# A change to a kernel

A Trainium2 kernel in raw Bass. Each change is traced through the code before it is run; then its result is given, and at the end why.

## The inputs

From the reference program:

~~~python
D_MODEL = 1024
BATCH = 1
SEQ = 256
DEPTH = 1
DEC_BATCH = 8
DEC_SEQ = 1
PAST_LEN = 2048
PAGE_SIZE = 128
D_MIX = D_MODEL
DA = D_MIX // 2
H_A = 8
BH = DA // H_A
DB = D_MIX - DA
H_B = 4
DV = DB // H_B
DK = DV // 2
GATE_RANK = 16
GATE_TAU = 16.0
GLA_CHUNK = 64
CONV_W = 4
C_RG = 8.0
IN_COLS = 2 * DA + 2 * H_B * DK + 2 * DB + GATE_RANK
N_EXPERTS = 32
TOP_K = 4
D_FF = D_MODEL
SWIGLU_ALPHA = 1.702
SWIGLU_LIMIT = 7.0
MOE_BLOCK = 128
N_META = 16
EPS = 1e-6
kernel_name = 'hymba_rglru_gla_moe_step'
_drawn_inputs = setup_inputs
def setup_inputs(seed: int = 0) -> dict:
    key = jax.random.key(seed)
    ks = iter(jax.random.split(key, 40))
    nrm = lambda shape, scale: scale * jax.random.normal(next(ks), shape, jnp.float32)
    a_base = jax.random.uniform(next(ks), (DEPTH, DA), jnp.float32, 0.9, 0.999) ** (1.0 / C_RG)
    lam = jnp.log(a_base) - jnp.log1p(-a_base)
    return {
        'x_prompt': nrm((BATCH, SEQ, D_MODEL), 1.0),
        'x_sample': nrm((DEC_BATCH, DEC_SEQ, D_MODEL), 1.0),
        'state_conv': nrm((DEPTH, DEC_BATCH, CONV_W - 1, DA), 1.0),
        'state_lru': nrm((DEPTH, DEC_BATCH, DA), 0.5),
        'state_gla': nrm((DEPTH, DEC_BATCH, H_B, DK, DV), 0.5),
        'meta': nrm((N_META, D_MODEL), 1.0),
        'g_mix': 1.0 + nrm((DEPTH, D_MODEL), 0.02),
        'w_in': nrm((DEPTH, D_MODEL, IN_COLS), D_MODEL ** -0.5),
        'conv_w': nrm((DEPTH, CONV_W, DA), CONV_W ** -0.5),
        'conv_b': nrm((DEPTH, DA), 0.02),
        'w_rg_a': nrm((DEPTH, H_A, BH, BH), BH ** -0.5),
        'b_rg_a': nrm((DEPTH, DA), 0.02),
        'w_rg_x': nrm((DEPTH, H_A, BH, BH), BH ** -0.5),
        'b_rg_x': nrm((DEPTH, DA), 0.02),
        'lam': lam,
        'gn_a': 1.0 + nrm((DEPTH, DA), 0.02),
        'w_gate_up': nrm((DEPTH, GATE_RANK, H_B * DK), GATE_RANK ** -0.5),
        'b_gate': nrm((DEPTH, H_B * DK), 0.1),
        'gn_b': 1.0 + nrm((DEPTH, DV), 0.02),
        'w_out': nrm((DEPTH, D_MIX, D_MODEL), D_MIX ** -0.5),
        'g_ffn': 1.0 + nrm((DEPTH, D_MODEL), 0.02),
        'w_router': nrm((DEPTH, D_MODEL, N_EXPERTS), D_MODEL ** -0.5),
        'b_router': nrm((DEPTH, N_EXPERTS), 0.01),
        'w_gu': nrm((DEPTH, N_EXPERTS, D_MODEL, 2 * D_FF), D_MODEL ** -0.5),
        'b_gu': nrm((DEPTH, N_EXPERTS, 2 * D_FF), 0.02),
        'w_down': nrm((DEPTH, N_EXPERTS, D_FF, D_MODEL), D_FF ** -0.5),
        'b_down': nrm((DEPTH, N_EXPERTS, D_MODEL), 0.02),
        'g_final': 1.0 + nrm((D_MODEL,), 0.02),
    }
def setup_inputs(seed=0):
    import zlib
    import numpy as np
    out = dict(_drawn_inputs(seed))
    spreads = {}
    factors = {'b_rg_a': 5.676, 'b_rg_x': 4.087, 'b_gu': 6.325, 'b_down': 7.29, 'g_final': 3.073}
    for name, (base, spread) in spreads.items():
        noise = np.random.default_rng([zlib.crc32(name.encode()), seed]).standard_normal(out[name].shape)
        drawn = base * np.exp(spread * noise) if base else spread * noise
        out[name] = __import__('jax').numpy.asarray(drawn.astype(out[name].dtype))
    for name, factor in factors.items():
        out[name] = (out[name] * factor).astype(out[name].dtype)
    return out
~~~

## The kernel

This version passes the check below. Parts that the changes do not touch are left out, as marked.

~~~python
import concourse.bass as bass
from concourse import mybir
from contextlib import ExitStack
def hybrid_layer_kernel(nc, A, O):
    fp32 = mybir.dt.float32
    i32 = mybir.dt.int32
    ALU = mybir.AluOpType
    ACT = mybir.ActivationFunctionType
    AX = mybir.AxisListType
    P = 128
    NM = A["meta"].shape[0]
    SEQ, D = A["x_prompt"].shape[1:]
    NB = A["x_sample"].shape[0]
    TP = NM + SEQ
    NT = TP + NB
    DA = A["state_lru"].shape[2]
    HB, DK, DV = A["state_gla"].shape[2:]
    GR = A["w_gate_up"].shape[1]
    NE, FF = A["w_gu"].shape[1], A["w_down"].shape[2]
    EPS = 1e-6
    CH = 64
    SB = 16
    NCH = SEQ // CH
    NSB = CH // SB
    KD = D // P
    MA = DA // P
    HP = HB // 2
    TC = 3
    TL = NT - 2 * P
    NF = 2 * FF // P
    C_RG, TAU, TOPK = 8.0, 16.0, 4
    ALPHA, LIMIT = 1.702, 7.0
    CLAMP = 40.0
    S = 64
# ... lines 35 to 40 stand in the diff
        sems = {}
        def sem(name):
            if name not in sems:
                sems[name] = ctx.enter_context(nc.semaphore(name))
            return sems[name]
        def sb(stack, name, shape, dt=fp32):
            return stack.enter_context(nc.sbuf_tensor(name, shape, dt))
        raw = sb(ctx, "raw", [P, NPIECE, 2048])
        yacc = sb(ctx, "yacc", [P, TC, D])
        ident = sb(ctx, "ident", [P, P])
        slot_no = sb(ctx, "slot_no", [P, 2 * S])
        ones = sb(ctx, "ones", [P, P])
        pv = sb(ctx, "pv", [P, 47])
        bguT = sb(ctx, "bguT", [P, NF, NE])
        pos = sb(ctx, "pos", [P, TC, NV + 2])
        gate = sb(ctx, "gate", [P, TC, NE])
# ... lines 57 to 60 left out
        wv = sb(mx, "wv", [P, 3, KD, 512])
        uT = sb(mx, "uT", [P, KD, NT])
        proj = sb(mx, "proj", [P, 20, NT])
        wlr = sb(mx, "wlr", [P, KD, GR])
# ... lines 65 to 72 left out
        xr = sb(me, "xr", [P, 512])
        xT = sb(me, "xT", [P, 4, 2, S])
        sel = sb(me, "sel", [P, TC, S])
        guS = sb(me, "guS", [P, D])
        hS = sb(me, "hS", [P, 2, 8 * S])
        actT = sb(me, "actT", [P, KD, S])
        Gm = sb(me, "Gm", [P, TC, 2 * S])
        GT = sb(me, "GT", [P, TC * P])
        yS = sb(me, "yS", [P, 512])
        tri = sb(me, "tri", [P, P])
        me.close()
        ps = ctx.enter_context(nc.psum_tensor("ps", [P, 8, 512], fp32))
        def flat(a):
            return a.rearrange("p a n -> p (a n)")
# ... lines 87 to 118 left out
        first = Area(flat(raw[:, 4:8, :]))
# ... lines 120 to 134 left out
        S0 = flat(wv[:, 0])[:, 0:2048].rearrange("p (b a v) -> p b a v", b=NB, a=HP)
        Sn = flat(wv[:, 0])[:, 2048:4096].rearrange("p (b a v) -> p b a v", b=NB, a=HP)
# ... lines 137 to 147 left out
        eps = small[:, 110:111]
        ssq, rstd = small[:, 0:3], small[:, 4:7]
        nsp8, la0, la1, la2 = (small[:, 8 + 4 * n:12 + 4 * n] for n in range(4))
        WA = flat(tt)[:, 0:MA * P].rearrange("p (m n) -> p m n", m=MA)
        WX = flat(tt)[:, MA * P:2 * MA * P].rearrange("p (m n) -> p m n", m=MA)
        rt = Area(flat(raw[:, 8:10, :]))
        rt.cut(TC * D)
        wr = rt.cut(KD, NE)
        brow = rt.cut(NE)
        lg = rt.cut(TC, NE)
        em = rt.cut(TC, NE)
        mk = rt.cut(TC, NE)
        eq = rt.cut(TC, NE)
        gtv = rt.cut(TC, NE)
        u2T = flat(raw[:, 10:12, :])[:, 0:KD * TC * P].rearrange("p (k t) -> p k t", k=KD)
        gff = flat(raw[:, 10:12, :])[:, 3072:4096]
# ... lines 164 to 172 stand in the diff
        x = A["x_prompt"]
        block = ctx.enter_context(nc.Block())
        TILES = [("in_lr", lambda k: wlr[:, k, :], None)]
        for name, w, slot in (("in_qk", wqk, 0), ("in_xa", wxa, 8), ("in_v", wv[:, 0], 4), ("in_ya", wv[:, 1], 12), ("in_g", wv[:, 2], 16)):
            for m in range(4):
                TILES.append((name, (lambda k, w=w, m=m: w[:, k, m * P:(m + 1) * P]), slot + m))
# ... lines 179 to 182 left out
        def e_of(i):
            return i if isinstance(i, int) else i % NE
        def by_tile(ap):
            return ap.rearrange("a (r c) -> (a r) c", c=P)
        by_act = [(pin[0:8, :], by_tile(A["g_mix"])), (pin[8:24, :], by_tile(A["conv_w"][0])),
                  (cst[0:24, :], A["state_conv"][0].rearrange("b j n -> (b j) n")), (cst[24:32, :], A["state_lru"][0]),
                  (bgr[0:NE, :], A["b_gu"][0]), (pin[36:40, :], by_tile(A["lam"])), (pin[40:44, :], by_tile(A["gn_a"]))]
        by_pool = [(pin[24:28, :], by_tile(A["conv_b"])), (pin[28:32, :], by_tile(A["b_rg_a"])), (pin[32:36, :], by_tile(A["b_rg_x"])),
                   (pin[44:46, :], by_tile(A["b_gate"])), (pin[46:47, :], A["gn_b"])]
        @block.sync
        def _(sp):
            def load(dst, src, name):
                sp.dma_start(dst, src).then_inc(sem(name), 16)
            load(yacc[0:NM, 0, :], A["meta"], "x_in")
            load(yacc[NM:P, 0, :], x[0, 0:P - NM, :], "x_in")
            load(yacc[:, 1, :], x[0, P - NM:2 * P - NM, :], "x_in")
            sp.wait_ge(sem("tail_zero"), 1)
            load(yacc[0:TP - 2 * P, 2, :], x[0, 2 * P - NM:SEQ, :], "x_in")
            load(yacc[TP - 2 * P:TL, 2, :], A["x_sample"][:, 0, :], "x_in")
            win = A["w_in"][0].rearrange("(k p) n -> p k n", p=P)
            load(wlr[:, :, :], win[:, :, 2560:2576], "in_lr")
            sp.wait_ge(sem("par_in"), 16 * len(by_act))
            sp.wait_ge(sem("par_in_pool"), 16 * len(by_pool))
# ... lines 206 to 213 left out
            sp.wait_ge(sem("proj_done"), V_TILES[-1] + 1)
            for b in range(NB):
                load(S0[:, b], A["state_gla"][0, b].rearrange("(a h) k v -> (h k) a v", h=2), "s0_in")
            sp.wait_ge(sem("proj_done"), len(TILES))
            load(wout, A["w_out"][0].rearrange("(k p) n -> p k n", p=P), "wout_in")
            sp.wait_ge(sem("gla_state"), NCH + 1)
            sp.dma_start(O["gla_p"][0, 0].rearrange("(a h) k v -> (h k) a v", h=2), Sg[NCH % 2]).then_inc(sem("out_mix"), 16)
            sp.wait_ge(sem("sample_state"), 1)
            for b in range(NB):
                sp.dma_start(O["gla_s"][0, b].rearrange("(a h) k v -> (h k) a v", h=2), Sn[:, b]).then_inc(sem("out_mix"), 16)
            sp.wait_ge(sem("rows_ready"), 1)
            sp.dma_start(O["conv_p"][0, 0], OS[0:3, :]).then_inc(sem("out_mix"), 16)
            sp.dma_start(O["conv_s"][0, :, 0:2, :], A["state_conv"][0, :, 1:3, :]).then_inc(sem("out_mix"), 16)
            sp.dma_start(O["conv_s"][0, :, 2, :], OS[3:3 + NB, :]).then_inc(sem("out_mix"), 16)
            sp.dma_start(O["lru_p"][0], OS[3 + NB:4 + NB, :]).then_inc(sem("out_mix"), 16)
            sp.dma_start(O["lru_s"][0], OS[4 + NB:NO, :]).then_inc(sem("out_mix"), 16)
            sp.wait_ge(sem("out_mix"), 16 * (1 + NB + 5))
            sp.wait_ge(sem("mix_ready"), MA + 1)
            load(gff, A["g_ffn"].broadcast_to([P, D]), "router_in")
            load(wr, A["w_router"][0].rearrange("(k p) e -> p k e", p=P), "router_in")
            load(brow[0:1, :], A["b_router"], "router_in")
            sp.wait_ge(sem("h_ready"), 6)
            load(bdn, A["b_down"][0], "bdn_in")
            def piece(p, i, first=False):
                if not first:
                    sp.wait_ge(sem(f"used{p}"), i)
                e = e_of(i)
                if p in GU:
                    src = A["w_gu"][0, bass.ds(e, 1), p * P:(p + 2) * P, :].rearrange("e (p k) n -> p (e k) n", p=P)
                    load(raw[:, p:p + 2, :], src, f"piece_in{p}")
                else:
                    r = (p - 8) * 2 * P
                    src = A["w_down"][0, bass.ds(e, 1), r:r + 2 * P, :].rearrange("e (p k) n -> p (e k) n", p=P)
                    load(raw[:, p, :].rearrange("p (k n) -> p k n", k=2), src, f"piece_in{p}")
            for p in (4, 6):
                piece(p, 0, first=True)
            sp.wait_ge(sem("gd_turned"), 1)
            sp.wait_ge(sem("pos_ready"), 1)
            for p in DN:
# ... lines 253 to 278 stand in the diff
            sp.wait_ge(sem("y_ready"), 2)
            sp.dma_start(O["y_p"][0, P - NM:2 * P - NM, :], yout[:, 1, :]).then_inc(sem("out_y"), 16)
            sp.wait_ge(sem("y_ready"), 3)
# ... lines 282 to 305 stand in the diff
                pool.dma_start(dst, src).then_inc(sem("par_in_pool"), 16)
            pool.memset(ident[:, :], 0.0).then_inc(sem("zeroed"), 1)
            pool.memset(ones[:, :], 1.0).then_inc(sem("zeroed"), 1)
            pool.memset(cm[:, :], 1.0).then_inc(sem("zeroed"), 1)
            pool.memset(WA, 0.0).then_inc(sem("zeroed"), 1)
            pool.memset(WX, 0.0).then_inc(sem("zeroed"), 1)
            pool.wait_ge(sem("zeroed"), 5)
            pool.affine_select(out=ident[:, :], in_=ident[:, :], compare_op=ALU.not_equal, fill=1.0,
# ... lines 314 to 316 left out
            pool.iota(slot_no[:, :].rearrange("p (a s) -> p a s", a=2), pattern=[[0, 2], [1, S]], base=0,
                      channel_multiplier=0, allow_small_or_imprecise_dtypes=True).then_inc(sem("slot_no_ready"), 1)
            for m in range(MA):
                for h in range(2):
                    r = slice(64 * h, 64 * h + 64)
                    pool.dma_start(WA[r, m, 64 * h:64 * h + 64], A["w_rg_a"][0, 2 * m + h]).then_inc(sem("wrg_in"), 16)
                    pool.dma_start(WX[r, m, 64 * h:64 * h + 64], A["w_rg_x"][0, 2 * m + h]).then_inc(sem("wrg_in"), 16)
# ... lines 324 to 332 left out
        def _(act):
            chain = [0]
            def link(ins):
                chain[0] += 1
                ins.then_inc(sem("act_chain"), 1)
                act.wait_ge(sem("act_chain"), chain[0])
            for dst, src in by_act:
                act.dma_start(dst, src).then_inc(sem("par_in"), 16)
            act.wait_ge(sem("x_in"), 80)
            for c in range(TC):
                act.activation(xn[:, c, :], yacc[:, c, :], ACT.Square, accum_out=ssq[:, c:c + 1]).then_inc(sem("ssq"), 1)
            act.wait_ge(sem("var"), 1)
            act.activation(rstd, ssq, ACT.Sqrt).then_inc(sem("std"), 1)
            act.wait_ge(sem("lam_abs"), 1)
            act.activation(la1, la0, ACT.Exp, scale=-1.0).then_inc(sem("lam_exp"), 1)
            act.wait_ge(sem("z_abs"), 1)
            link(act.activation(bc, bc, ACT.Exp, scale=-1.0))
            act.activation(bc, bc, ACT.Ln, bias=1.0).then_inc(sem("z_log"), 1)
# ... lines 351 to 364 left out
            for c, (t0, n) in enumerate(chunks):
                act.wait_ge(sem("turned"), c + 1)
                act.activation(VT[0:n, c, :], ps[0:n, 4 + 2 * (c % 2), :], ACT.Copy).then_inc(sem("vt"), 1)
                act.activation(KT[0:n, c, :], ps[0:n, 5 + 2 * (c % 2), 0:HB * DK], ACT.Copy).then_inc(sem("vt"), 1)
            act.wait_ge(sem("vs_turned"), 1)
            act.activation(vs[0:NB, :], ps[0:NB, 6, :], ACT.Copy).then_inc(sem("vs_ready"), 1)
            for t in YA_TILES:
                take(t, ACT.Gelu_apprx_tanh)
            for m in range(MA):
                act.wait_ge(sem("rg_done"), 2 * m + 1)
                act.activation(rr[:, m, :], ps[:, 4 + 2 * (m % 2), 0:NT], ACT.Sigmoid, bias=pv[:, BRA + m:BRA + m + 1]).then_inc(sem("rg_sig"), 1)
                act.wait_ge(sem("rg_done"), 2 * m + 2)
                act.activation(ii[:, m, :], ps[:, 5 + 2 * (m % 2), 0:NT], ACT.Sigmoid, bias=pv[:, BRX + m:BRX + m + 1]).then_inc(sem("rg_sig"), 1)
# ... lines 378 to 381 left out
            act.activation(T2, T2, ACT.Exp, scale=-0.5).then_inc(sem("a_ready"), 1)
            act.activation(tt, tt, ACT.Sqrt, scale=2.0).then_inc(sem("om_root"), 1)
# ... lines 384 to 389 left out
            act.activation(aa[:, 0, :], aa[:, 0, :], ACT.Exp, scale=-0.5).then_inc(sem("rstd_a"), 1)
            act.wait_ge(sem("o_done"), 1)
            act.wait_ge(sem("b_used"), 1)
            for a in range(HP):
                act.activation(tt[:, 2 * a:2 * a + 2, TP:NT], sampled[:, a], ACT.Square).then_inc(sem("o_sq"), 1)
            act.activation(tt[:, :, 0:TP], ps[:, 0:HB, 0:TP], ACT.Square).then_inc(sem("o_sq"), 1)
            act.wait_ge(sem("b_sum"), 1)
            link(act.activation(T3, ps[:, 4:8, 0:NT], ACT.Ln, scale=1.0 / DV, bias=eps))
            act.activation(T3, T3, ACT.Exp, scale=-0.5).then_inc(sem("rstd_b"), 1)
            def turn_u2(c):
                for n in (2 * c, 2 * c + 1):
                    act.wait_ge(sem("u2_turned"), n + 1)
                    act.activation(u2T[:, 4 * (n % 2):4 * (n % 2) + 4, c * P:(c + 1) * P],
                                   ps[:, n, :].rearrange("p (k t) -> p k t", k=4), ACT.Copy).then_inc(sem("u2T_ready"), 1)
            for c in range(TC):
# ... lines 405 to 407 left out
                act.activation(u2[:, c, :], yacc[:, c, :], ACT.Square, accum_out=ssq[:, c:c + 1]).then_inc(sem("ssq"), 1)
                act.wait_ge(sem("var"), c + 2)
                act.activation(rstd[:, c:c + 1], ssq[:, c:c + 1], ACT.Sqrt).then_inc(sem("std"), 1)
# ... lines 411 to 416 left out
            act.activation(GTd, ps[0:NE, 0, 0:TC * P], ACT.Copy).then_inc(sem("gd_ready"), 1)
            def gathered_rows(n):
                act.wait_ge(sem("gathered"), n + 1)
                if not isinstance(n, int) or n >= 1:
                    act.wait_ge(sem("x_turned"), n)
                act.activation(xr[:, :], ps[:, 5, :], ACT.Copy).then_inc(sem("xr_ready"), 1)
            def turned_rows(n):
                act.wait_ge(sem("x_turned"), n + 1)
                if not isinstance(n, int) or n >= 1:
                    act.wait_ge(sem("used6"), n)
# ... lines 427 to 461 stand in the diff
            def link(*many):
                for ins in many:
                    chain[0] += 1
                    ins.then_inc(sem("dve_chain"), 1)
                dve.wait_ge(sem("dve_chain"), chain[0])
            dve.memset(eps, EPS).then_inc(sem("eps_ready"), 1)
            dve.memset(yacc[:, 2, :], 0.0).then_inc(sem("tail_zero"), 1)
# ... lines 469 to 475 left out
            dve.tensor_copy(bguT[:, :, :], ps[:, 2, :].rearrange("p (f e) -> p f e", f=NF)).then_inc(sem("par_ready"), 1)
            dve.wait_ge(sem("ssq"), TC)
            dve.tensor_scalar(ssq, ssq, 1.0 / D, EPS, ALU.mult, ALU.add).then_inc(sem("var"), 1)
            dve.wait_ge(sem("std"), 1)
            link(dve.reciprocal(rstd, rstd))
            for c in range(TC):
                dve.tensor_scalar(xn[:, c, :], yacc[:, c, :], rstd[:, c:c + 1], None, ALU.mult).then_inc(sem("xn_ready"), 1)
            dve.wait_ge(sem("par_ready"), 3)
            for k in range(KD):
# ... lines 485 to 489 left out
            link(dve.tensor_scalar(la0, la1, 2.0, None, ALU.add))
            link(dve.reciprocal(la0, la0))
# ... lines 492 to 544 left out
            for mine, other, dst in ((up, low, qE[1]), (low, up, qE[0])):
                link(dve.scalar_tensor_tensor(out=dst[mine], in0=qk[0][mine], scalar=DK ** -0.5, in1=qE[0][mine], op0=ALU.mult, op1=ALU.mult),
                     dve.tensor_scalar(qS[0 if mine is low else 1][mine], qk[0][mine, :, TP:NT], DK ** -0.5, None, ALU.mult))
                dve.memset(dst[other], 0.0).then_inc(sem("qk_ready"), 1)
# ... lines 549 to 578 left out
            for c, (t0, n) in enumerate(chunks):
                dve.wait_ge(sem("scored"), c + 1)
                for half in range(2):
                    dve.tensor_tensor(PT[0:n, c, half:HB:2, 0:n],
                                      ps[0:n, 4 + 2 * (c % 2) + half, 0:128].rearrange("p (a t) -> p a t", a=HP)[:, :, 0:n],
                                      cm[0:n, 0:n].unsqueeze(1).broadcast_to([n, HP, n]), ALU.mult).then_inc(sem("masked"), 1)
# ... lines 585 to 587 left out
            dve.tensor_tensor(Sn, ps[:, 4:8, :].rearrange("p q (b a v) -> p (q b) a v", b=2, a=HP),
                              proj[:, 2:4, TP:NT].rearrange("p a b -> p b a").unsqueeze(3).broadcast_to([P, NB, HP, DV]), ALU.mult).then_inc(sem("v_used"), 1)
            dve.wait_ge(sem("v_used"), 1)
            dve.tensor_tensor(Sn, Sn, S0, ALU.add).then_inc(sem("sample_state"), 1)
# ... lines 592 to 643 left out
            for c in range(TC):
                r = rows_of[c]
                for n in range(2):
                    dve.wait_ge(sem("out_done"), 2 * c + n + 1)
                    dst = yacc[0:r, c, n * 512:(n + 1) * 512]
                    dve.tensor_tensor(dst, ps[0:r, 2 * c + n, :], dst, ALU.add).then_inc(sem("h_ready"), 1)
                dve.wait_ge(sem("ssq"), TC + c + 1)
                dve.tensor_scalar(ssq[:, c:c + 1], ssq[:, c:c + 1], 1.0 / D, EPS, ALU.mult, ALU.add).then_inc(sem("var"), 1)
                dve.wait_ge(sem("std"), c + 2)
# ... lines 653 to 663 left out
            dve.tensor_tensor(em, lg, top[:, :, 0:1].broadcast_to([P, TC, NE]), ALU.subtract).then_inc(sem("lg_shift"), 1)
            link(dve.tensor_reduce(out=ssq, in_=gtv, axis=AX.X, op=ALU.add))
            link(dve.tensor_scalar(ssq, ssq, -1.0, float(TOPK), ALU.mult, ALU.add))
            link(*[dve.tensor_tensor_scan(out=mk[:, c, :], data0=ones[:, 0:NE], data1=eq[:, c, :], initial=0.0,
                                          op0=ALU.mult, op1=ALU.add) for c in range(TC)])
            link(dve.tensor_tensor(mk, mk, ssq.unsqueeze(2).broadcast_to([P, TC, NE]), ALU.is_le))
            link(dve.tensor_tensor(mk, mk, eq, ALU.mult))
            link(dve.tensor_tensor(mk, mk, gtv, ALU.add))
            dve.wait_ge(sem("tri_ready"), 2)
            dve.tensor_tensor(mk, mk, valid.unsqueeze(2).broadcast_to([P, TC, NE]), ALU.mult).then_inc(sem("mask_ready"), 1)
# ... lines 674 to 676 left out
            link(dve.tensor_reduce(out=ssq, in_=em, axis=AX.X, op=ALU.add))
            link(dve.tensor_scalar(ssq, ssq, 1e-30, None, ALU.max))
            link(dve.reciprocal(ssq, ssq))
            dve.tensor_tensor(em, em, ssq.unsqueeze(2).broadcast_to([P, TC, NE]), ALU.mult).then_inc(sem("gates_ready"), 1)
            dve.wait_ge(sem("gates_ready"), 1)
            dve.wait_ge(sem("rank_done"), 1)
            link(dve.tensor_scalar(lg, ps[:, 7, 0:TC * NE].rearrange("p (c e) -> p c e", c=TC), 1.0, None, ALU.add))
            link(dve.tensor_tensor(lg, lg, mk, ALU.mult))
            rounds = NV // NE
            link(*[dve.tensor_scalar(pos[:, :, r * NE:(r + 1) * NE], lg, -1.0 - r * S, None, ALU.add) for r in range(rounds)],
                 dve.memset(pos[:, :, NV:NV + 2], -1.0),
                 dve.tensor_copy(gate[:, :, :], em),
                 dve.tensor_reduce(out=la0[:, 0:1], in_=ps[:, 7, TC * NE:(TC + 1) * NE], axis=AX.X, op=ALU.max))
            dve.engine_nop().then_inc(sem("pos_ready"), 1)
            dve.tensor_scalar(flag[:, :], la0[:, 0:1], float(S), None, ALU.is_gt).then_inc(sem("flag_ready"), 1)
            dve.wait_ge(sem("pos_ready"), 1)
            dve.wait_ge(sem("slot_no_ready"), 1)
            def one_hot(n):
                if not isinstance(n, int) or n >= 1:
                    dve.wait_ge(sem("gathered"), n)
                dve.tensor_tensor(sel[:, :, :], slot_no[:, 0:S].unsqueeze(1).broadcast_to([P, TC, S]),
# ... lines 698 to 747 stand in the diff
            pe.wait_ge(sem("par_in"), 16 * len(by_act))
            pe.wait_ge(sem("par_in_pool"), 16 * len(by_pool))
            pe.transpose(ps[:, 0, 0:47], pin[0:47, :], ident[0:47, 0:47])
            for m in range(MA):
                pe.transpose(ps[:, 1, 32 * m:32 * m + 32], cst[0:32, m * P:(m + 1) * P], ident[0:32, 0:32])
            for f in range(NF):
                last = pe.transpose(ps[:, 2, NE * f:NE * (f + 1)], bgr[0:NE, 2 * P * (f // 2) + f % 2:2 * P * (f // 2 + 1):2], ident[0:NE, 0:NE])
# ... lines 755 to 757 left out
            for k in range(KD):
                for c in range(TC):
                    r = rows_of[c]
                    last = pe.transpose(ps[:, k, c * P:c * P + r], xn[0:r, c, k * P:(k + 1) * P], ident[0:r, 0:r])
                last.then_inc(sem("u_turned"), 1)
            pe.wait_ge(sem("uT_ready"), KD)
            def project(t):
# ... lines 765 to 770 left out
                for k in range(KD):
                    last = pe.matmul(ps[0:rows, t % 4, 0:NT], w(k), uT[:, k, :], start=(k == 0), stop=(k == KD - 1))
# ... lines 773 to 783 left out
            for c, (t0, n) in enumerate(chunks):
# ... lines 785 to 790 left out
                last.then_inc(sem("turned"), 1)
# ... lines 792 to 798 left out
            for c, (t0, n) in enumerate(chunks):
                if c >= 2:
                    pe.wait_ge(sem("masked"), 2 * (c - 1))
                for h in range(HB):
                    a, r = h // 2, slice(64 * (h % 2), 64 * (h % 2) + 64)
                    for i in range(max(1, n // SB)):
                        keys = kIl[r, a, :] if c == 0 else kI[r, a, i, (c - 1) * CH:c * CH]
                        col = a * CH + SB * i
# ... lines 807 to 913 left out
            for c in range(TC):
                last = pe.transpose(ps[0:NE, 0, c * P:(c + 1) * P], em[:, c, :], ident[:, :])
            last.then_inc(sem("gd_turned"), 1)
            pe.wait_ge(sem("gd_ready"), 1)
            def gather(n):
                pe.wait_ge(sem("sel_ready"), n + 1)
                for c in range(TC):
                    for w in range(2):
                        last = pe.matmul(ps[S * w:S * w + S, 5, :], sel[:, c, :], u2[:, c, w * 512:(w + 1) * 512], start=(c == 0), stop=(c == TC - 1))
                last.then_inc(sem("gathered"), 1)
            def turn_rows(n):
                pe.wait_ge(sem("xr_ready"), n + 1)
                for q in range(4):
                    last = pe.transpose(ps[:, 5, q * P:(q + 1) * P], xr[:, 2 * P * (q // 2) + q % 2:2 * P * (q // 2 + 1):2], ident[:, :])
                last.then_inc(sem("x_turned"), 1)
# ... lines 929 to 938 stand in the diff
                        for w in range(2):
                            col = w * 1024 + n * 512
# ... lines 941 to 1015 stand in the diff
_OUTS = [("y_p", (1, 256, 1024)), ("y_s", (8, 1, 1024)), ("conv_p", (1, 1, 3, 512)), ("lru_p", (1, 1, 512)),
         ("gla_p", (1, 1, 4, 64, 128)), ("conv_s", (1, 8, 3, 512)), ("lru_s", (1, 8, 512)), ("gla_s", (1, 8, 4, 64, 128))]
def kernel(**inputs):
    import numpy as np
    import concourse.bacc as bacc
# ... lines 1021 to 1032 left out
~~~

## The check

Each version is built for the chip and then run in the instruction-level simulator with its race detector on. The run must end, and the outputs must be finite and agree with the reference within bounds. A version can fail by a data race, a semaphore race, a deadlock, NaN or inf, wrong values, a read of memory that it has not written, or a refusal by the build. The simulator fills memory that was never written with NaN and refuses most reads of bytes that still belong to an earlier tile.

## Change 1, to the kernel above

~~~diff
--- before.py
+++ after.py
@@ -35,6 +35,7 @@
     NV = NE * -(-NT // S)
     NPIECE = 12
     GU = list(range(0, 8, 2))
+    SPLIT = 3 * NE // 4
     DN = list(range(8, 12))
     ctx = ExitStack()
     with ctx:
@@ -164,9 +165,12 @@
         valid = small[:, 90:93]
         bdn = flat(hS)[0:NE, :]
         GTd = guS[0:NE, 0:TC * P]
-        gfin = flat(raw[:, 0:1, :])[:, 0:D]
-        yout = flat(raw[:, 1:3, :])[:, 0:TC * D].rearrange("p (c d) -> p c d", c=TC)
+        gfin = raw[:, 8, 0:D]
+        yout = flat(raw[:, 9:11, :])[:, 0:TC * D].rearrange("p (c d) -> p c d", c=TC)
         junk = raw[:, 4, 0:D]
+        yS_end = xr
+        GT_end = xT.rearrange("p q h s -> p (q h s)")[:, 0:TC * P]
+        actT_end = guS[:, 0:KD * S].rearrange("p (k s) -> p k s", k=KD)
         chunks = [(0, NM)] + [(NM + CH * c, CH) for c in range(NCH)]
         rows_of = [P, P, TL]
         sampled = ps[:, 7, 0:2 * HP * NB].rearrange("p (a b h) -> p a h b", a=HP, h=2)
@@ -253,26 +257,28 @@
                 piece(p, 0, first=True)
             for p in GU:
                 piece(p, 1)
-            with sp.Fori(2, NE) as i:
+            def round_of(i):
                 for p in GU:
                     piece(p, i)
                 for p in DN:
                     piece(p, i - 1)
+            with sp.Fori(2, SPLIT) as i:
+                round_of(i)
             sp.wait_ge(sem("flag_ready"), 1)
             over = sp.value_load(flag[0:1, 0:1], min_val=0, max_val=1)
-            last = over * (NV - NE) + NE
             with sp.If(over):
-                with sp.Fori(NE, NV) as i:
-                    for p in GU:
-                        piece(p, i)
-                    for p in DN:
-                        piece(p, i - 1)
+                with sp.Fori(SPLIT, SPLIT + NV - NE) as i:
+                    round_of(i)
+            more = over * (NV - NE)
+            with sp.Fori(SPLIT, NE) as i:
+                round_of(i + more)
+            n = more + (NE - 1)
             for p in DN:
-                sp.wait_ge(sem(f"used{p}"), last - 1)
+                sp.wait_ge(sem(f"used{(p - 8) // 2 * 2}"), n + 1)
                 r = (p - 8) * 2 * P
-                load(raw[:, p, :].rearrange("p (k n) -> p k n", k=2),
+                load(raw[:, p - 8, :].rearrange("p (k n) -> p k n", k=2),
                      A["w_down"][0, NE - 1, r:r + 2 * P, :].rearrange("(p k) n -> p k n", p=P), f"piece_in{p}")
-            sp.wait_ge(sem("used0"), last)
+            sp.wait_ge(sem("used8"), n)
             load(gfin, A["g_final"].rearrange("(a n) -> a n", a=1).broadcast_to([P, D]), "gfin_in")
             sp.wait_ge(sem("y_ready"), 1)
             sp.dma_start(O["y_p"][0, 0:P - NM, :], yout[NM:P, 0, :]).then_inc(sem("out_y"), 16)
@@ -282,24 +288,24 @@
             sp.dma_start(O["y_p"][0, 2 * P - NM:SEQ, :], yout[0:TP - 2 * P, 2, :]).then_inc(sem("out_y"), 16)
             sp.dma_start(O["y_s"][:, 0, :], yout[TP - 2 * P:TL, 2, :]).then_inc(sem("out_y"), 16)
             sp.wait_ge(sem("out_y"), 64)
-        def passes(eng, body, load_flag=True):
+        def passes(eng, body, finish):
             body(0)
             body(1)
-            with eng.Fori(2, NE) as i:
+            with eng.Fori(2, SPLIT) as i:
                 body(i)
             eng.wait_ge(sem("flag_ready"), 1)
             over = eng.value_load(flag[0:1, 0:1], min_val=0, max_val=1)
             with eng.If(over):
-                with eng.Fori(NE, NV) as i:
+                with eng.Fori(SPLIT, SPLIT + NV - NE) as i:
                     body(i)
-            last = over * (NV - NE) + NE
-            body(last, ahead=False)
-            body(last + 1, ahead=False, between=False)
-            return last
+            more = over * (NV - NE)
+            with eng.Fori(SPLIT, NE - 1) as i:
+                body(i + more)
+            finish(more + (NE - 1))
         PAIR = (6, 4, 2)
-        def lags(i, ahead, between):
+        def lags(i):
             n = i if isinstance(i, int) else NE
-            return ahead, between and n >= 1, n >= 2
+            return n >= 1, n >= 2
         @block.gpsimd
         def _(pool):
             for dst, src in by_pool:
@@ -427,35 +433,51 @@
                 act.activation(xT[:, :, :, :].rearrange("p q h s -> p (q h s)"), ps[:, 5, :], ACT.Copy).then_inc(sem("xT_ready"), 1)
             gathered_rows(0)
             turned_rows(0)
-            def body(i, ahead=True, between=True):
-                do_i, do_j, do_m = lags(i, ahead, between)
+            def body(i):
+                do_j, do_m = lags(i)
                 if do_j:
                     act.wait_ge(sem("clipped"), i)
                     act.wait_ge(sem("product"), i)
                     act.activation(hS[:, 0, :], hS[:, 0, :], ACT.Sigmoid, scale=ALPHA).then_inc(sem("sig_ready"), 1)
-                if do_i:
-                    gathered_rows(i + 1)
-                    act.wait_ge(sem("used6"), i + 1)
-                    if do_j:
-                        act.wait_ge(sem("gu_turned"), i)
-                    act.activation(guS[:, :].rearrange("p (a n) -> p a n", a=2), ps[:, 0:2, :], ACT.Copy).then_inc(sem("guS_ready"), 1)
+                gathered_rows(i + 1)
+                gu_rows(i)
                 if do_j:
-                    act.wait_ge(sem("used11"), i)
-                    if do_m:
-                        act.wait_ge(sem("scattered"), TC * (i - 1))
-                    act.activation(yS[:, :], ps[:, 4, :], ACT.Copy).then_inc(sem("yS_ready"), 1)
-                if do_i:
-                    turned_rows(i + 1)
+                    down_rows(i)
+                turned_rows(i + 1)
                 if do_j:
                     act.wait_ge(sem("gt_turned"), i)
                     act.activation(GT[:, :], ps[:, 6, 0:TC * P], ACT.Copy).then_inc(sem("GT_ready"), 1)
-            last = passes(act, body)
-            for c in range(TC):
-                act.wait_ge(sem("added"), TC * last + c + 1)
-                act.activation(junk, yacc[:, c, :], ACT.Square, accum_out=ssq[:, c:c + 1]).then_inc(sem("ssq"), 1)
-                act.wait_ge(sem("ssq"), 2 * TC + c + 1)
-            act.wait_ge(sem("var"), 2 + TC)
-            act.activation(rstd, ssq, ACT.Sqrt).then_inc(sem("std"), 1)
+            def gu_rows(i):
+                act.wait_ge(sem("used6"), i + 1)
+                if not isinstance(i, int) or i >= 1:
+                    act.wait_ge(sem("gu_turned"), i)
+                act.activation(guS[:, :].rearrange("p (a n) -> p a n", a=2), ps[:, 0:2, :], ACT.Copy).then_inc(sem("guS_ready"), 1)
+            def down_rows(i):
+                act.wait_ge(sem("used11"), i)
+                if not isinstance(i, int) or i >= 2:
+                    act.wait_ge(sem("scattered"), TC * (i - 1))
+                act.activation(yS[:, :], ps[:, 4, :], ACT.Copy).then_inc(sem("yS_ready"), 1)
+            def finish(n):
+                act.wait_ge(sem("clipped"), n)
+                act.wait_ge(sem("product"), n)
+                act.activation(hS[:, 0, :], hS[:, 0, :], ACT.Sigmoid, scale=ALPHA).then_inc(sem("sig_ready"), 1)
+                gu_rows(n)
+                act.wait_ge(sem("clipped"), n + 1)
+                act.wait_ge(sem("product"), n + 1)
+                act.activation(hS[:, 0, :], hS[:, 0, :], ACT.Sigmoid, scale=ALPHA).then_inc(sem("sig_ready"), 1)
+                down_rows(n)
+                act.wait_ge(sem("gt_turned"), n)
+                act.activation(GT[:, :], ps[:, 6, 0:TC * P], ACT.Copy).then_inc(sem("GT_ready"), 1)
+                act.wait_ge(sem("gt_turned"), n + 1)
+                act.activation(GT_end, ps[:, 1, 0:TC * P], ACT.Copy).then_inc(sem("GT_ready"), 1)
+                act.wait_ge(sem("used11"), n + 1)
+                act.activation(yS_end[:, :], ps[:, 0, :], ACT.Copy).then_inc(sem("yS_ready"), 1)
+                for c in range(TC):
+                    act.wait_ge(sem("added"), TC * n + c + 1)
+                    act.activation(junk, yacc[:, c, :], ACT.Square, accum_out=ssq[:, c:c + 1]).then_inc(sem("sq_end"), 1)
+                    act.wait_ge(sem("sq_end"), c + 1)
+                    act.activation(rstd[:, c:c + 1], ssq[:, c:c + 1], ACT.Sqrt, scale=1.0 / D, bias=eps).then_inc(sem("std_end"), 1)
+            passes(act, body, finish)
         @block.vector
         def _(dve):
             chain = [0]
@@ -698,50 +720,69 @@
                                   pos[:, :, bass.ds(n, 1)].broadcast_to([P, TC, S]), ALU.is_equal).then_inc(sem("sel_ready"), 1)
             one_hot(0)
             one_hot(1)
-            def body(i, ahead=True, between=True):
-                do_i, do_j, do_m = lags(i, ahead, between)
-                i_is_first = isinstance(i, int) and i == 0
+            def act_of(i):
+                turned = ps[:, 2:4, :].rearrange("p a (k t s) -> p t (a k) s", k=4, t=2)
+                dve.wait_ge(sem("gu_turned"), i)
+                for n in range(2):
+                    dve.tensor_tensor(hS[:, n, :].rearrange("p (k s) -> p k s", k=8), turned[:, n],
+                                      bguT[:, 8 * n:8 * n + 8, bass.ds(e_of(i - 1), 1)].broadcast_to([P, 8, S]), ALU.add).then_inc(sem("biased"), 1)
+                dve.wait_ge(sem("biased"), 2 * i)
+                dve.tensor_scalar(hS[:, 0, :], hS[:, 0, :], LIMIT, None, ALU.min).then_inc(sem("clipped"), 1)
+                dve.tensor_scalar(hS[:, 1, :], hS[:, 1, :], LIMIT, -LIMIT, ALU.min, ALU.max).then_inc(sem("lin_clipped"), 1)
+                dve.wait_ge(sem("clipped"), i)
+                dve.wait_ge(sem("lin_clipped"), i)
+                dve.scalar_tensor_tensor(out=hS[:, 1, :], in0=hS[:, 1, :], scalar=1.0, in1=hS[:, 0, :], op0=ALU.add, op1=ALU.mult).then_inc(sem("product"), 1)
+            def weigh(i):
+                if not isinstance(i, int) or i >= 2:
+                    dve.wait_ge(sem("gt_turned"), i - 1)
+                for c in range(TC):
+                    dve.tensor_scalar(Gm[:, c, :], slot_no[:, :], pos[:, c, bass.ds(i - 1, 1)], gate[:, c, bass.ds(e_of(i - 1), 1)],
+                                      ALU.is_equal, ALU.mult).then_inc(sem("gm_ready"), 1)
+            def act_done(i, out):
+                dve.wait_ge(sem("product"), i)
+                dve.wait_ge(sem("sig_ready"), i)
+                dve.tensor_tensor(out.rearrange("p k s -> p (k s)"), hS[:, 1, :], hS[:, 0, :], ALU.mult).then_inc(sem("act_ready"), 1)
+            def collect(c):
+                dst = yacc[:, c, :].rearrange("p (a n) -> p a n", a=2)
+                dve.tensor_tensor(dst, ps[:, PAIR[c]:PAIR[c] + 2, :], dst, ALU.add).then_inc(sem("added"), 1)
+            def body(i):
+                do_j, do_m = lags(i)
                 if do_j:
-                    turned = ps[:, 2:4, :].rearrange("p a (k t s) -> p t (a k) s", k=4, t=2)
-                    dve.wait_ge(sem("gu_turned"), i)
-                    for n in range(2):
-                        dve.tensor_tensor(hS[:, n, :].rearrange("p (k s) -> p k s", k=8), turned[:, n],
-                                          bguT[:, 8 * n:8 * n + 8, bass.ds(e_of(i - 1), 1)].broadcast_to([P, 8, S]), ALU.add).then_inc(sem("biased"), 1)
-                    dve.wait_ge(sem("biased"), 2 * i)
-                    dve.tensor_scalar(hS[:, 0, :], hS[:, 0, :], LIMIT, None, ALU.min).then_inc(sem("clipped"), 1)
-                    dve.tensor_scalar(hS[:, 1, :], hS[:, 1, :], LIMIT, -LIMIT, ALU.min, ALU.max).then_inc(sem("lin_clipped"), 1)
-                    dve.wait_ge(sem("clipped"), i)
-                    dve.wait_ge(sem("lin_clipped"), i)
-                    dve.scalar_tensor_tensor(out=hS[:, 1, :], in0=hS[:, 1, :], scalar=1.0, in1=hS[:, 0, :], op0=ALU.add, op1=ALU.mult).then_inc(sem("product"), 1)
-                    if do_m:
-                        dve.wait_ge(sem("gt_turned"), i - 1)
-                    for c in range(TC):
-                        dve.tensor_scalar(Gm[:, c, :], slot_no[:, :], pos[:, c, bass.ds(i - 1, 1)], gate[:, c, bass.ds(e_of(i - 1), 1)],
-                                          ALU.is_equal, ALU.mult).then_inc(sem("gm_ready"), 1)
-                    dve.wait_ge(sem("product"), i)
-                    dve.wait_ge(sem("sig_ready"), i)
+                    act_of(i)
+                    weigh(i)
                     if do_m:
                         dve.wait_ge(sem("used11"), i - 1)
-                    dve.tensor_tensor(actT[:, :, :].rearrange("p k s -> p (k s)"), hS[:, 1, :], hS[:, 0, :], ALU.mult).then_inc(sem("act_ready"), 1)
-                if do_m or i_is_first:
+                    act_done(i, actT[:, :, :])
+                if do_m:
                     for c in range(TC):
-                        if do_m:
-                            dve.wait_ge(sem("scattered"), TC * (i - 2) + c + 1)
-                        else:
-                            dve.wait_ge(sem("bd_done"), 2 * c + 2)
-                        dst = yacc[:, c, :].rearrange("p (a n) -> p a n", a=2)
-                        dve.tensor_tensor(dst, ps[:, PAIR[c]:PAIR[c] + 2, :], dst, ALU.add).then_inc(sem("added"), 1)
-                if do_i:
-                    one_hot(i + 2)
-            passes(dve, body)
-            dve.wait_ge(sem("ssq"), 3 * TC)
-            dve.tensor_scalar(ssq, ssq, 1.0 / D, EPS, ALU.mult, ALU.add).then_inc(sem("var"), 1)
-            dve.wait_ge(sem("std"), 2 + TC)
-            link(dve.reciprocal(rstd, rstd))
-            dve.wait_ge(sem("gfin_in"), 16)
-            for c in range(TC):
-                dve.scalar_tensor_tensor(out=yout[:, c, :], in0=yacc[:, c, :], scalar=rstd[:, c:c + 1], in1=gfin,
-                                         op0=ALU.mult, op1=ALU.mult).then_inc(sem("y_ready"), 1)
+                        dve.wait_ge(sem("scattered"), TC * (i - 2) + c + 1)
+                        collect(c)
+                elif not do_j:
+                    for c in range(TC):
+                        dve.wait_ge(sem("bd_done"), 2 * c + 2)
+                        collect(c)
+                one_hot(i + 2)
+            def finish(n):
+                act_of(n)
+                weigh(n)
+                dve.wait_ge(sem("used11"), n - 1)
+                act_done(n, actT[:, :, :])
+                for c in range(TC):
+                    dve.wait_ge(sem("scattered"), TC * (n - 2) + c + 1)
+                    collect(c)
+                act_of(n + 1)
+                act_done(n + 1, actT_end)
+                weigh(n + 1)
+                for c in range(TC):
+                    dve.wait_ge(sem("scattered"), TC * (n - 1) + c + 1)
+                    collect(c)
+                dve.wait_ge(sem("gfin_in"), 16)
+                for c in range(TC):
+                    dve.wait_ge(sem("std_end"), c + 1)
+                    link(dve.reciprocal(rstd[:, c:c + 1], rstd[:, c:c + 1]))
+                    dve.scalar_tensor_tensor(out=yout[:, c, :], in0=yacc[:, c, :], scalar=rstd[:, c:c + 1], in1=gfin,
+                                             op0=ALU.mult, op1=ALU.mult).then_inc(sem("y_ready"), 1)
+            passes(dve, body, finish)
         @block.tensor
         def _(pe):
             pe.wait_ge(sem("ident_ready"), 1)
@@ -929,10 +970,8 @@
             pe.wait_ge(sem("pos_ready"), 1)
             gather(0)
             turn_rows(0)
-            def body(i, ahead=True, between=True):
-                do_i, do_j, do_m = lags(i, ahead, between)
-                first = isinstance(i, int) and i == 0
-                def gu(k):
+            def gu(i, k0, k1):
+                for k in range(k0, k1):
                     if k % 2 == 0:
                         pe.wait_ge(sem(f"piece_in{k}"), 16 * i + 16)
                     for n in range(2):
@@ -941,75 +980,92 @@
                             last = pe.matmul(ps[S * w:S * w + S, n, :], xT[:, k % 4, k // 4, :], raw[:, k, col:col + 512], start=(k == 0), stop=(k == KD - 1))
                     if k % 2 == 1:
                         last.then_inc(sem(f"used{k - 1}"), 1)
-                def dn(p):
-                    pe.wait_ge(sem(f"piece_in{p}"), 16 * (i - 1) + 16)
-                    for q in range(2):
-                        k = 2 * (p - 8) + q
-                        for w in range(2):
-                            col = q * 1024 + w * 512
-                            last = pe.matmul(ps[S * w:S * w + S, 4, :], actT[:, k, :], raw[:, p, col:col + 512], start=(k == 0), stop=(k == KD - 1))
-                    last.then_inc(sem(f"used{p}"), 1)
-                def biases():
-                    pe.wait_ge(sem("bdn_in"), 16)
-                    for c in range(TC):
-                        for n in range(2):
-                            pe.matmul(ps[:, PAIR[c] + n, :], GTd[:, c * P:(c + 1) * P], bdn[:, n * 512:(n + 1) * 512], start=True, stop=True).then_inc(sem("bd_done"), 1)
-                def scatter():
-                    pe.wait_ge(sem("yS_ready"), i - 1)
-                    pe.wait_ge(sem("GT_ready"), i - 1)
-                    if do_j:
-                        pe.wait_ge(sem("biased"), 2 * i)
-                    if do_j and not do_i:
-                        pe.wait_ge(sem("xT_ready"), i + 1)
-                    for c in range(TC):
-                        for n in range(2):
-                            last = pe.matmul(ps[:, PAIR[c] + n, :], GT[S * n:S * n + S, c * P:(c + 1) * P], yS[S * n:S * n + S, :], start=True, stop=True)
+            def dn(i, p, acts, weights, bank):
+                pe.wait_ge(sem(f"piece_in{p}"), 16 * (i - 1) + 16)
+                for q in range(2):
+                    k = 2 * (p - 8) + q
+                    for w in range(2):
+                        col = q * 1024 + w * 512
+                        last = pe.matmul(ps[S * w:S * w + S, bank, :], acts[:, k, :], weights[:, col:col + 512], start=(k == 0), stop=(k == KD - 1))
+                last.then_inc(sem(f"used{p}"), 1)
+            def spread_rows(weights, values, start, stop):
+                for c in range(TC):
+                    for n in range(2):
+                        last = pe.matmul(ps[:, PAIR[c] + n, :], weights[S * n:S * n + S, c * P:(c + 1) * P], values[S * n:S * n + S, :], start=start, stop=stop)
+                    if stop:
                         last.then_inc(sem("scattered"), 1)
-                if do_i:
-                    pe.wait_ge(sem("xT_ready"), i + 1)
-                    if do_j:
-                        pe.wait_ge(sem("guS_ready"), i)
-                    gu(0)
-                    gu(1)
-                    gu(2)
-                    gu(3)
+            def scatter(i):
+                pe.wait_ge(sem("yS_ready"), i - 1)
+                pe.wait_ge(sem("GT_ready"), i - 1)
+                pe.wait_ge(sem("biased"), 2 * i)
+                spread_rows(GT, yS, True, True)
+            def turn_weights(i, bank):
+                pe.wait_ge(sem("gm_ready"), TC * i)
+                for c in range(TC):
+                    last = pe.transpose(ps[:, bank, c * P:(c + 1) * P], Gm[:, c, :], ident[:, :])
+                last.then_inc(sem("gt_turned"), 1)
+            def turn_gu(i):
+                pe.wait_ge(sem("guS_ready"), i + 1)
+                for f in range(8):
+                    last = pe.transpose(ps[:, 2 + f // 4, (f % 4) * P:(f % 4 + 1) * P], guS[:, 2 * P * (f // 2) + f % 2:2 * P * (f // 2 + 1):2], ident[:, :])
+                last.then_inc(sem("gu_turned"), 1)
+            def biases():
+                pe.wait_ge(sem("bdn_in"), 16)
+                for c in range(TC):
+                    for n in range(2):
+                        pe.matmul(ps[:, PAIR[c] + n, :], GTd[:, c * P:(c + 1) * P], bdn[:, n * 512:(n + 1) * 512], start=True, stop=True).then_inc(sem("bd_done"), 1)
+            def body(i):
+                do_j, do_m = lags(i)
+                first = isinstance(i, int) and i == 0
+                pe.wait_ge(sem("xT_ready"), i + 1)
+                if do_j:
+                    pe.wait_ge(sem("guS_ready"), i)
+                gu(i, 0, 4)
                 if do_m:
-                    scatter()
+                    scatter(i)
                 elif first:
                     biases()
-                if do_i:
-                    gu(4)
-                    gu(5)
-                    if do_m:
-                        pe.wait_ge(sem("added"), TC * (i - 1) + 2)
-                    else:
-                        pe.wait_ge(sem("added"), 2)
-                    gather(i + 1)
-                    gu(6)
-                    gu(7)
+                gu(i, 4, 6)
+                pe.wait_ge(sem("added"), TC * (i - 1) + 2 if do_m else 2)
+                gather(i + 1)
+                gu(i, 6, 8)
                 if do_j:
                     pe.wait_ge(sem("act_ready"), i)
-                    if do_m:
-                        pe.wait_ge(sem("added"), TC * i)
-                    else:
-                        pe.wait_ge(sem("added"), TC)
+                    pe.wait_ge(sem("added"), TC * i if do_m else TC)
                     for p in DN:
-                        dn(p)
-                if do_i:
-                    turn_rows(i + 1)
+                        dn(i, p, actT, raw[:, p, :], 4)
+                turn_rows(i + 1)
                 if do_j:
-                    pe.wait_ge(sem("gm_ready"), TC * i)
-                    for c in range(TC):
-                        last = pe.transpose(ps[:, 6, c * P:(c + 1) * P], Gm[:, c, :], ident[:, :])
-                    last.then_inc(sem("gt_turned"), 1)
-                if do_i:
-                    pe.wait_ge(sem("guS_ready"), i + 1)
-                    if first:
-                        pe.wait_ge(sem("added"), TC)
-                    for f in range(8):
-                        last = pe.transpose(ps[:, 2 + f // 4, (f % 4) * P:(f % 4 + 1) * P], guS[:, 2 * P * (f // 2) + f % 2:2 * P * (f // 2 + 1):2], ident[:, :])
-                    last.then_inc(sem("gu_turned"), 1)
-            passes(pe, body)
+                    turn_weights(i, 6)
+                if first:
+                    pe.wait_ge(sem("added"), TC)
+                turn_gu(i)
+            def finish(n):
+                pe.wait_ge(sem("xT_ready"), n + 1)
+                pe.wait_ge(sem("guS_ready"), n)
+                gu(n, 0, 4)
+                scatter(n)
+                gu(n, 4, 8)
+                pe.wait_ge(sem("act_ready"), n)
+                pe.wait_ge(sem("added"), TC * n)
+                dn(n, DN[0], actT, raw[:, DN[0], :], 4)
+                turn_gu(n)
+                for p in DN[1:]:
+                    dn(n, p, actT, raw[:, p, :], 4)
+                turn_weights(n, 6)
+                pe.wait_ge(sem("act_ready"), n + 1)
+                for p in DN:
+                    dn(n + 1, p, actT_end, raw[:, p - 8, :], 0)
+                    if p == DN[1]:
+                        turn_weights(n + 1, 1)
+                pe.wait_ge(sem("yS_ready"), n)
+                pe.wait_ge(sem("GT_ready"), n)
+                pe.wait_ge(sem("biased"), 2 * n + 2)
+                spread_rows(GT, yS, True, False)
+                pe.wait_ge(sem("yS_ready"), n + 1)
+                pe.wait_ge(sem("GT_ready"), n + 1)
+                spread_rows(GT_end, yS_end, False, True)
+            passes(pe, body, finish)
 _INS = ["x_prompt", "x_sample", "state_conv", "state_lru", "state_gla", "meta", "g_mix", "w_in", "conv_w", "conv_b",
         "w_rg_a", "b_rg_a", "w_rg_x", "b_rg_x", "lam", "gn_a", "w_gate_up", "b_gate", "gn_b", "w_out", "g_ffn",
         "w_router", "b_router", "w_gu", "b_gu", "w_down", "b_down", "g_final"]
~~~

### Trace

1. The diff, hunk by hunk.
 - Constants: `SPLIT = 24`.
 - Aliases: `gfin` moves to raw[8] and `yout` to raw[9:11]. `yS_end` is xr, `GT_end` is xT, `actT_end` is guS.
 - sync: the loops become 2..23, then (if over) 24..151, then 24..31 shifted by `more`. The last expert's w_down goes to raw[0:4] under `piece_in8..11`; gfin waits on `used8`.
 - `passes`: the bodies end at NE-2+more, then `finish(n)` runs. `lags` is reduced.
 - scalar: helpers, `finish`, and new semaphores `sq_end` and `std_end`.
 - vector: helpers and `finish`.
 - tensor: helpers with a bank argument. `finish` uses bank 0 for the last down product, bank 1 for the last weights, and one accumulated scatter.

2. Trip counts. NT = 280 and S = 64, so NV = 32*5 = 160. Without overflow the bodies are 0, 1, 2..23, 24..30, then finish(31). With overflow they are 0..23, 24..151, 152..158, then finish(159). No number is skipped or repeated. The last body calls `one_hot(i + 2)` at 160, inside the 162 columns of pos. `weigh(n + 1)` reads column n, at most 159. (n mod 32) = 31 matches `NE - 1` in the final load.

3. Counts entering finish(n): `added` = 3(n-1), `scattered` = 3(n-2); yS_ready, GT_ready, sig_ready and act_ready are n-1; gu_turned = n, used6 = n, used11 = n-1. `scatter(n)` wants yS_ready and GT_ready at n-1 and biased at 2n, all reachable. It raises scattered to 3(n-1), the vector engine collects, and `added` reaches 3n.

4. Can finish deadlock? PE does dn(n, 8) and `turn_gu(n)`, giving gu_turned n+1. The vector engine then does `act_of(n + 1)`. ACT has done `gu_rows(n)` and waits clipped and product n+1; both come without ACT. Its sigmoid gives sig_ready n+1, and only then does it copy bank 4. PE meanwhile needs act_ready n+1, which needs only that sigmoid. `weigh(n + 1)` waits gt_turned n, raised by `turn_weights(n, 6)` before PE's act_ready wait. PE's second weights turn waits gm_ready 3(n+1), raised by that weigh. ACT then gets gt_turned n+1 and used11 n+1. The chain closes without a cycle.

5. Is guS free when `act_done(n + 1, actT_end)` writes it? Its reader is turn_gu(n), and `act_of(n + 1)` begins with `dve.wait_ge(sem("gu_turned"), i)`, i = n+1. Free. Size: 8*64 = 512 of 1024 columns.

6. xT as `GT_end`: its readers are gu(n). ACT waits gt_turned n+1, from a later PE transpose, and matmuls complete in program order. xr as `yS_end`: its reader turn_rows(n) was waited for through x_turned n+1. Both have 512 columns per partition, enough for 384 and 512. `flat(hS)` already rearranges a tensor handle, so `xT.rearrange` is the same kind of operand.

7. Banks in finish. Bank 0 receives dn(n+1) after turn_gu waited `guS_ready` n+1, so the copy of banks 0:2 is over. Bank 1 likewise. While ACT reads bank 4 or 6, PE writes 0 or 1. ACT may read bank 1 while PE continues in bank 0. The final scatter writes 6,7,4,5,2,3 after yS_ready n (bank 4 read), GT_ready n (bank 6 read), biased 2n+2 (banks 2,3 read) and xT_ready n+1 (bank 5 read). The earlier collects were covered by added 3n. No conflict.

8. Accumulation over two experts: the first pass has start=True on each full bank, the second start=False on the same elements, with no other start into those banks between. The Trainium skill's PSUM page says such a matmul adds where the bit is set. The sum is right, and the scattered increments come only in the second pass.

9. Final norm: `accum_out=ssq[:, c]`, then `sq_end` c+1, Sqrt with scale 1/D and bias eps, `std_end`, reciprocal linked, product. This equals the old mean plus eps. eps is already a bias operand in the passing code. junk in raw[4] follows added 3n+c+1, after gu(n). gfin in raw[8] waits used8 at n, after dn(n, 8). yout in raw[9:11] is written after std_end, past dn(n, 9) and dn(n, 10).

10. Is raw[0:4] free for the last w_down? p = 8, 9 wait used0 at n+1; p = 10, 11 wait used2 at n+1. PE has finished gu(n) on those slots. The data bytes are safe.

11. Are the semaphores of those loads safe? The last sync trip (round n) issues GU pieces n, then `piece(p, i - 1)` for DN, load A into raw[8], which takes `piece_in8` from 16(n-1) to 16n. Next comes load B into raw[0], also `piece_in8`, to 16(n+1). Before the change B waited `used{p}` at last - 1, which implied that PE had waited for A. Now B waits only `used0` at n+1.

12. Does used0 = n+1 imply that A landed? PE raises it in `gu(n, 0, 4)` after waiting piece_in0, a load issued before A. PE's wait on A is in dn(n, 8), `piece_in8 >= 16n`, after `gu(n, 4, 8)`. Nothing between sync's issue of A and B waits for A, and PE's earlier waits on piece_in8 cover only 16(n-1). So A and B can both be in flight on one semaphore, without overflow at counts 480 to 496 to 512.

13. Could queue order close it? Both come from SP, but the skill's DMA page says completion is not FIFO per issuing engine: each of up to 16 engines posts its own +1, and a wait can pass on a later DMA's early completions. Thus wait 496 can be met by some of B's increments while part of A is missing, and raw[8] would be read early. The same holds for piece_in9, 10 and 11 through used0 and used2. No other printed wait orders A before B.

14. In normal timing A has a head start and gu(n, 2..8) lies between, so values may well come out right in a run; the fault is the ambiguous wait. A detector that treats DMAs of one queue as ordered would pass it. Counts, banks and aliases all close. The forecast is a semaphore race on `piece_in8`, present on the ordinary path, with the missing data order at raw[8] as its consequence.

Verdict before the run: it fails with a semaphore race (chance of passing: 30 in 100).

### Result

The version failed with a semaphore race.

~~~text
SemaphoreRace: PE (I-2835) waits for semaphore $128 piece_in8 >= 496, which can be met by SP (I-296) (incremented it to 496) and also by SP (I-322) (incremented it to 512): on hardware the wait may pass after either.
~~~

## Trying a fix

Steps 11 to 13 found it. I-2835 is PE's wait for 16n = 496 at n = 31, I-296 is load A and I-322 load B. A repair must order B's increments after A's; the same line mends `piece_in9`, `piece_in10` and `piece_in11`.

~~~diff
--- before.py
+++ after.py
@@ -276,4 +276,5 @@
             for p in DN:
                 sp.wait_ge(sem(f"used{(p - 8) // 2 * 2}"), n + 1)
+                sp.wait_ge(sem(f"piece_in{p}"), 16 * n)
                 r = (p - 8) * 2 * P
                 load(raw[:, p - 8, :].rearrange("p (k n) -> p k n", k=2),
~~~

At the added wait only A can complete the count 16n, since B is not yet issued. B's increments then follow all those that PE's wait counts, and PE's next wait, for 16(n + 1), counts everything. A depends only on `used{p}` at n - 1, already met, so no deadlock follows; no semaphore or space is added. The remaining risk is a second fault in `finish`, such as the accumulated scatter or the reused buffers, hidden by this stop. Chance of passing: 87 in 100.

The patched version passed the check.

The pass confirms that the check finds no race, deadlock or wrong value with the added wait; the patched version was not run on a chip. The patch cures the fault at all four `piece_in{p}` semaphores by ordering load B after load A has landed. It gives up their overlap in flight, which a separate semaphore would allow. So the words "must order B's increments after A's" above are too strict: a separate semaphore for B, or increments of B ordered after PE's wait for 16n, would also remove the race. B still waits for `used0` or `used2`, not for the down product, as the change intended.

## Why change 1 failed

The Trainium skill's DMA page gives the rule: the engines finish independently, so a later DMA's early increments can fill an earlier one's count. Before the change, `used{p}` at `last - 1` protected the wait, since PE raises it only after consuming the earlier load. A chip can be harmed too: the page reports stale partitions from such sharing on trn2; for this kernel that is not run.

The trace in hindsight. The forecast of the change was right, and steps 11 to 13 decided it. One clause of step 7 is false as written: `down_rows(n)` waits for `used11` at n, so while ACT reads bank 4, PE may already be writing bank 6 in `turn_weights(n, 6)`, not only bank 0 or 1. The banks still differ, so the step's conclusion stands.

Step 14's doubt about a detector that "treats DMAs of one queue as ordered" is settled for this wait: this checker does not take the increments of loads A and B as ordered. The pass of the patched version agrees with steps 4 to 9 on deadlock, banks, aliases and the accumulated scatter, as far as the simulator tests them. That `piece_in9`, `piece_in10` and `piece_in11` had the same fault follows from the code; the message names `piece_in8`, and no run tested the others alone.

To carry over. When a change moves a DMA to another buffer and so replaces the wait in front of it, check whether the old wait also proved that the previous DMA on the same semaphore had landed, or that the wait which counts it had passed. If nothing in front of the new DMA proves either, a wait for the previous DMA's count alone can be met by either DMA, even when both are issued from SP.
